# Two transformer layers with gated FFNs, stick-breaking and sparse attention

A Trainium2 kernel in Tile, and a series of changes to it. Each change is traced through the code, then its result is given.

The kernel carries 256 tokens of width 1024 through gated feed-forward blocks, a stick-breaking attention and a sparse attention with compressed, selected and window branches. `Weights` streams the matrices as numbered units: a sync-queue DMA fills a `wraw` tile, and `pump` splits it into a float32r part `hi` and a remainder `lo`, which `mm3` uses in three matmuls per product. `take()` hands the units out strictly in the order of `units`, and `done()` counts the units whose matmuls have been written. PSUM is divided into four `acc`, two `z` and two `aux` banks, while `kv_phase` returns a list `side` of small steps that run between the gate blocks of the following feed-forward. Tile derives the semaphores from the tile accesses, and slots of one tag pass on in first-write order.

## The inputs

The reference program's inputs, by name, type and shape:

~~~text
x: float32 [1, 256, 1024]
ffn1_norm: float32 [2, 1024]
ffn1_w_in: float32 [2, 1024, 5632]
ffn1_w_out: float32 [2, 2816, 1024]
mix_norm: float32 [2, 1024]
ffn2_norm: float32 [2, 1024]
ffn2_w_in: float32 [2, 1024, 5632]
ffn2_w_out: float32 [2, 2816, 1024]
sb_w_qkv: float32 [1, 1024, 3072]
sb_w_out: float32 [1, 1024, 1024]
kv_norm: float32 [1024]
nsa_w_kv: float32 [1024, 1536]
nsa_k_norm: float32 [3, 64]
cmp_pos_k: float32 [32, 64]
cmp_pos_v: float32 [32, 64]
cmp_k_w1: float32 [2048, 256]
cmp_k_w2: float32 [256, 64]
cmp_v_w1: float32 [2048, 256]
cmp_v_w2: float32 [256, 64]
nsa_w_in: float32 [1, 1024, 1072]
nsa_q_norm: float32 [1, 64]
nsa_w_out: float32 [1, 1024, 1024]
~~~

## The kernel

This version passes the check below. Parts that the changes do not touch are left out, as marked.

~~~python
from contextlib import ExitStack
import numpy as np
import concourse.bass as bass
import concourse.tile as tile
from concourse import mybir
F32 = mybir.dt.float32
R = mybir.dt.float32r
BF = mybir.dt.bfloat16
AF = mybir.ActivationFunctionType
OP = mybir.AluOpType
AX = mybir.AxisListType
PSUM = bass.MemoryType.PSUM
P = 128
S = 256
D = 1024
FF = 2816
NB = FF // 256
J1 = 6
CMP_J = 6
LOW = 100
H = 16
G = 4
DH = 64
NC_ = 15
EPS = 1e-6
NEG = -1e30
C_ID = 0
C_IND = 128
C_COS = C_IND + 2
C_SIN = C_COS + 32
C_COSC = C_SIN + 32
C_SINC = C_COSC + 16
C_SEL = C_SINC + 16
C_HH = C_SEL + 128
C_N = C_HH + 4
M_NU, M_NS, M_C, M_N = 0, 128, 256, 288
V_G = 0
V_KN = V_G + 56
V_QN = V_KN + 192
V_PK = V_QN + 64
V_PV = V_PK + 16
V_N = V_PV + 16
Q_BLOCKS = [[0, 1], [2, 3, 4], [5, 6, 7]]
Q_COLS = [304, 384, 384]
def _head(p, hh):
    return (2 * (p // 4) + hh) * 4 + p % 4
class Weights:
    def __init__(self, tc, pool, units, raws, bufs):
        self.tc, self.nc, self.pool, self.units = tc, tc.nc, pool, units
        self.raws, self.bufs = raws, bufs
        self.raw, self.hi, self.lo = {}, {}, {}
        self.on_pool = ()
        self.nl = self.ns = self.nt = self.nd = 0
    def load_part(self, j, parts):
        u = self.nl
        src = self.units[u]
        n = src.shape[-1]
        if j == 0:
            self.raw[u] = self.pool.tile([P, 1024], F32, tag="wraw", bufs=self.raws, name=f"wraw{u}")
        sl = slice(j * n // parts, (j + 1) * n // parts)
        self.nc.sync.dma_start(self.raw[u][:, sl], src[:, sl])
        if j == parts - 1:
            self.nl += 1
    def load(self):
        if self.nl < len(self.units):
            self.load_part(0, 1)
    def pump(self, slack=1, parts=1):
        u = self.ns
        if u >= len(self.units) or u >= self.nd + self.bufs - slack:
            return False
        while self.nl <= u:
            self.load()
        nc = self.nc
        n = self.units[u].shape[-1]
        hi = self.hi[u] = self.pool.tile([P, 1024], R, tag="wh", bufs=self.bufs, name=f"wh{u}")
        lo = self.lo[u] = self.pool.tile([P, 1024], R, tag="wl", bufs=self.bufs, name=f"wl{u}")
        raw = self.raw.pop(u)
        prio = self.tc.cur_priority
        self.tc.cur_priority = prio + LOW
        for j in range(parts):
            sl = slice(j * n // parts, (j + 1) * n // parts)
            nc.scalar.activation(hi[:, sl], raw[:, sl], AF.Copy)
            e = nc.gpsimd if u in self.on_pool else nc.vector
            e.tensor_tensor(lo[:, sl], raw[:, sl], hi[:, sl].bitcast(F32), op=OP.subtract)
        self.tc.cur_priority = prio
        self.ns += 1
        self.load()
        return True
    def done(self, n=1):
        self.nd += n
    def take(self):
        u = self.nt
        while self.ns < u + 1:
            assert self.pump(0)
        self.nt += 1
        return self.hi.pop(u), self.lo.pop(u)
def build(tc, ctx, a, out, stop=None):
    nc = tc.nc
    cp = ctx.enter_context(tc.tile_pool(name="cp", bufs=1))
    wp = ctx.enter_context(tc.tile_pool(name="wp", bufs=1))
    rp = ctx.enter_context(tc.tile_pool(name="rp", bufs=1))
    ps = ctx.enter_context(tc.tile_pool(name="ps", bufs=1, space=PSUM))
    def acc(name):
        return ps.tile([P, 512], F32, tag="acc", bufs=4, name=name)
    def accs(name):
        return [acc(f"{name}{i}") for i in range(2)]
    def zbank(name):
        return ps.tile([P, 512], F32, tag="z", bufs=2, name=name)
    def aux(name):
        return ps.tile([P, 512], F32, tag="aux", bufs=2, name=name)
    def mm3(o, xh, xl, wh, wl, start, stop):
        nc.tensor.matmul(o, xh, wh, start=start, stop=False, skip_group_check=True)
        nc.tensor.matmul(o, xh, wl, start=False, stop=False, skip_group_check=True)
        nc.tensor.matmul(o, xl, wh, start=False, stop=stop, skip_group_check=True)
    units = []
    def add(name, n=None):
        w = a[name]
        units.extend(w[i] for i in range(w.shape[0] if n is None else n))
    add("f1i0"), add("f1o0"), add("qkv"), add("sbo"), add("f2i0"), add("f2o0")
    add("kv")
    f1i1 = [a["f1i1"][i] for i in range(4 * NB)]
    units.extend(f1i1[:4 * CMP_J])
    add("cmp")
    units.extend(f1i1[4 * CMP_J:])
    add("f1o1"), add("nsi0"), add("nsi1")
    nso = len(units)
    add("nso"), add("f2i1"), add("f2o1")
    W = Weights(tc, wp, units, raws=5, bufs=6)
    W.on_pool = range(nso, nso + 8)
    h = rp.tile([P, 2, D], F32, name="h")
    xT = rp.tile([P, 8, S], F32, tag="hTl", bufs=2, name="xT")
    vec = cp.tile([P, V_N], F32, name="vec")
    cst = cp.tile([P, C_N], F32, name="cst")
    w2 = cp.tile([P, 2, 2, DH], F32, name="w2")
    nc.scalar.dma_start(vec[:, 0:V_KN], a["vec"][:, 0:V_KN])
# ... lines 136 to 147 left out
    mhalf = cp.tile([P, 16], F32, name="mhalf")
    nc.gpsimd.memset(mhalf, -0.5)
    identb = cp.tile([P, P], BF, name="identb")
    negU = cp.tile([P, P], R, name="negU")
    negO = cp.tile([P, P], R, name="negO")
    msb = cp.tile([P, 384], BF, name="msb")
    mns = cp.tile([P, 288], BF, name="mns")
    def consts():
        msk = rp.tile([P, 2, S], F32, tag="hg", bufs=2, name="msk").rearrange("p a b -> p (a b)")
        nc.sync.dma_start(msk[:, 0:M_N], a["msk"])
        nc.gpsimd.memset(msb, 0.0)
        nc.gpsimd.memset(negO.bitcast(F32), -1.0)
        nc.vector.tensor_copy(identb, ident)
        nc.vector.tensor_copy(negU, msk[:, M_NU:M_NU + P])
        for c in (0, 256):
            nc.vector.tensor_scalar(msb[:, c:c + P], msk[:, M_NU:M_NU + P], -NEG, None, op0=OP.mult)
        for c in (0, 128):
            nc.vector.tensor_copy(mns[:, c:c + P], msk[:, M_NS:M_NS + P])
        nc.vector.tensor_copy(mns[:, 256:288], msk[:, M_C:M_C + 32])
    def rstd_of(src_sum, n, width, name):
        v = rp.tile([P, 16], F32, tag="rsv", bufs=2, name=f"rsv_{name}")
        nc.vector.tensor_scalar(v[:, :n], src_sum, 1.0 / width, EPS, op0=OP.mult, op1=OP.add)
        return v
    class Norm:
        pass
    ssq = {}
    def square(t, hf):
        if hf == 0:
            ssq[t] = rp.tile([P, 2], F32, tag="ssq", bufs=4, name=f"ssq{nc.next_id() if hasattr(nc, 'next_id') else ''}")
        sc = rp.tile([P, 512], BF, tag="sqs", bufs=1, name="sqs")
        nc.scalar.activation(sc, h[:, t, hf * 512:(hf + 1) * 512], AF.Square, accum_out=ssq[t][:, hf:hf + 1])
    def rstd(t):
        s = rp.tile([P, 1], F32, tag="rss", bufs=4, name="rss")
        nc.vector.tensor_tensor(s, ssq[t][:, 0:1], ssq[t][:, 1:2], op=OP.add)
        nc.vector.tensor_scalar(s, s, 1.0 / D, EPS, op0=OP.mult, op1=OP.add)
        r = rp.tile([P, 3], F32, tag="rstd", bufs=6, name="rstd")
# ... lines 184 to 187 left out
    def split_h(src, t, hf, gi, dst):
        hg = rp.tile([P, 4, P], F32, tag="hg", bufs=2, name="hg")
# ... lines 190 to 195 left out
    def resid(t, hf, o, fac):
        sl = h[:, t, hf * 512:(hf + 1) * 512]
        nc.vector.scalar_tensor_tensor(sl, o, fac, sl, op0=OP.mult, op1=OP.add)
    def tsplit(t, hf, targets):
        p = aux("hTp")
        for c in range(4):
            k = (hf * 4 + c) * P
            nc.tensor.transpose(p[:, c * P:(c + 1) * P], h[:, t, k:k + P], ident)
        for gi, dst in targets:
            split_h(p.rearrange("p (c t) -> p c t", c=4), t, hf, gi, dst)
    class HT:
        def __init__(self, name):
            self.name, self.t = name, None
        def __getitem__(self, i):
            if self.t is None:
                self.t = [rp.tile([P, 8, S], R, tag=f"hT{x}", bufs=2, name=f"hT{x}_{self.name}") for x in "hl"]
            return self.t[i]
    new_hT = HT
    def tail(mm, o, fac, targets):
# ... lines 215 to 242 left out
        return rs, [lambda: tsplit(1, 0, targets), lambda: tsplit(1, 1, targets)]
    def proj_block(n, hT, first, post, o, extra=None):
        w = {}
        def piece(i, u2, t):
            if post:
                post.pop(0)()
            for u in (2 * u2, 2 * u2 + 1):
                if u not in w:
                    w[u] = W.take()
                wh, wl = w[u]
                for c in range(2):
                    k = u * 2 + c
                    mm3(o[t], hT[0][:, k, t * P:(t + 1) * P], hT[1][:, k, t * P:(t + 1) * P],
                        wh[:, c * n:(c + 1) * n], wl[:, c * n:(c + 1) * n], k == 0, k == 7)
                if t == 1:
                    W.done()
                W.pump()
        order = [(u, t) for t in range(2) for u in range(2)] if first and post else [(u, t) for u in range(2) for t in range(2)]
        return [lambda i=i, u=u, t=t: piece(i, u, t) for i, (u, t) in enumerate(order)]
# ... lines 262 to 281 left out
    def token_diag(rs):
        d = rp.tile([P, 256], F32, tag="sqs", bufs=1, name="diag")
        for t in range(2):
            nc.vector.tensor_scalar(d[:, t * P:(t + 1) * P], ident, rs[t][:, 2:3], None, op0=OP.mult)
        return d
    def token_row(d):
        p = aux("rB")
        nc.tensor.matmul(p[:, 0:256], negO.bitcast(F32), d, start=True, stop=True)
        rB = rp.tile([P, 256], F32, tag="rB", bufs=1, name="rB")
        nc.scalar.activation(rB, p[:, 0:256], AF.Copy)
        return rB
    def ffn_pool(l):
        return tc.tile_pool(name=f"ffn{l}", bufs=1)
    def ffn(l, hT, rs, post, targets, side=(), pool=None):
        side = list(side)
        with ExitStack() as es:
            fp = pool or es.enter_context(ffn_pool(l))
            gT, gs = {}, {}
            def part(j):
                i = int(j >= J1)
                if i not in gT:
                    gT[i] = [fp.tile([P, 2 * (NB - J1 if i else J1), S], R, tag=f"gT{x}{i}", bufs=1,
                                     name=f"gT{x}{i}{l}") for x in "hl"]
                return gT[i], 2 * (j - J1 * i)
            def gate(j, t, o):
                sil = fp.tile([P, 512], F32, tag="ab", bufs=2, name="sil")[:, 0:256]
                g = fp.tile([P, 256], F32, tag="g", bufs=2, name="g")
                nc.scalar.activation(sil, o[t][:, 0:256], AF.Silu, scale=rs[t][:, 0:1])
                nc.vector.scalar_tensor_tensor(g, o[t][:, 256:512], rs[t][:, 0:1], sil, op0=OP.mult, op1=OP.mult)
                gs[j, t] = g
# ... lines 312 to 322 left out
            def gate_t(j, c, o, rB):
                ab = fp.tile([P, 512], F32, tag="ab", bufs=2, name="ab")
                g = fp.tile([P, 256], F32, tag="g", bufs=2, name="g")
# ... lines 326 to 359 left out
            def mm(k, t, hf):
                wh, wl = ws[k]
                gp, c0 = part(k // 2)
                c = c0 + k % 2
                mm3(o[t][hf], gp[0][:, c, t * P:(t + 1) * P], gp[1][:, c, t * P:(t + 1) * P],
                    wh[:, hf * 512:hf * 512 + 512], wl[:, hf * 512:hf * 512 + 512], k == 0, k == 2 * NB - 1)
# ... lines 366 to 375 left out
            def last(t, hf):
                for k in range(n, n + 4):
                    mm(k, t, hf)
                    if t == 1 and hf == 1:
                        W.done()
            return tail(last, o, 0.5, targets)
    def stick(hT, rs, post, targets):
        tc.keep_in_program_order(nc.scalar.preload_act_table_set("natural_log_exp_and_others"))
        with tc.tile_pool(name="sb", bufs=1) as sp:
            oT = [sp.tile([P, 8, S], R, name="oTh"), sp.tile([P, 8, S], R, name="oTl")]
            vp = [[sp.tile([P, 2, 192], R, name=f"vp{i}{x}") for x in "hl"] for i in range(3)]
# ... lines 387 to 390 left out
            def evac(p, o):
                q = qk[p] = sp.tile([P, 2, 256], F32, tag="qk", bufs=2, name="qk")
# ... lines 393 to 403 left out
            def trans(p):
# ... lines 405 to 409 left out
                x = qkT[p] = [sp.tile([P, 512], R, tag=f"qkT{i}", bufs=2, name="qkT") for i in "hl"]
                nc.scalar.activation(x[0], ap, AF.Copy)
                nc.vector.tensor_tensor(x[1], ap, x[0].bitcast(F32), op=OP.subtract)
            def scores(p):
                zz = z[p] = [zbank(f"z{i}") for i in range(2)]
                xh, xl = qkT[p]
                for hh in range(2):
                    nc.tensor.matmul(zz[hh][:, 0:384], identb, msb, start=True, stop=False, skip_group_check=True)
                for b in range(2):
                    for i, j in ((xh, xh), (xh, xl), (xl, xh)):
                        for hh in range(2):
                            r = slice(hh * 64, hh * 64 + 64)
                            o = zz[hh][:, 0:256] if b == 0 else zz[hh][:, 256:384]
                            nc.tensor.matmul(o, i[r, 256 + b * P:256 + (b + 1) * P], j[r, b * P:256], start=False,
                                             stop=False, skip_group_check=True)
                es = []
                for hh in range(2):
                    e = sp.tile([P, 384], F32, tag="e", bufs=4, name="e")
                    nc.scalar.activation(e, zz[hh][:, 0:384], AF.Abs)
                    nc.scalar.activation(e, e, AF.Exp, scale=-1.0)
                    nc.scalar.activation(e, e, AF.Ln, bias=1.0)
                    es.append(e)
                spx[p] = []
                for hh in range(2):
                    s = sp.tile([P, 384], F32, tag="s", bufs=2, name="s")
                    nc.vector.scalar_tensor_tensor(s, zz[hh][:, 0:384], 0.0, es[hh], op0=OP.max, op1=OP.add)
                    x = [sp.tile([P, 384], R, tag=f"sp{i}", bufs=2, name="spx") for i in "hl"]
                    nc.vector.tensor_copy(x[0], s)
                    nc.vector.tensor_tensor(x[1], s, x[0].bitcast(F32), op=OP.subtract)
                    spx[p].append(x)
            def sums(p):
                wx[p] = []
                for hh in range(2):
# ... lines 443 to 447 left out
                    w = sp.tile([P, 384], F32, tag="s", bufs=2, name="w")
                    nc.scalar.activation(w, zz[:, 0:384], AF.Exp)
                    x = [sp.tile([P, 384], R, tag=f"wx{i}", bufs=2, name="wx") for i in "hl"]
# ... lines 451 to 487 left out
            def mm(k, t, hf):
                while len(ws) <= k:
                    ws.append(W.take())
                wh, wl = ws[k]
                c = hf * 512
                mm3(oo[t][hf], oT[0][:, k, t * P:(t + 1) * P], oT[1][:, k, t * P:(t + 1) * P],
                    wh[:, c:c + 512], wl[:, c:c + 512], k == 0, k == 7)
            def chunk(k):
                for t in range(2):
                    for hf in range(2):
                        mm(k, t, hf)
                W.done()
                W.pump()
# ... lines 501 to 516 left out
            def last(t, hf):
                for k in range(4 if t else 7, 8):
                    mm(k, t, hf)
                    if t == 1 and hf == 1:
                        W.done()
            return tail(last, oo, 1.0, targets)
    def kv_phase(hT, rs, post, st):
        kp = st["pool"]
        kD = st["kD"] = [kp.tile([P, G, 544], R, name=f"kD{x}") for x in "hl"]
        V = st["V"] = [kp.tile([P, 2, 2, 2, 192], R, name=f"V{x}") for x in "hl"]
        vcB = st["vcB"] = [kp.tile([64, 2, 2, P], R, name=f"vcB{x}") for x in "hl"]
        fp = st["fp"]
        ta = fp.tile([P, 2560], F32, tag="gTh1", bufs=1, name="kva")
        tb = fp.tile([P, 2560], F32, tag="gTl1", bufs=1, name="kvb")
        KC = ta[:, 0:1024].rearrange("p (t c) -> p t c", t=2)
        KR = ta[:, 1024:2048].rearrange("p (t b c) -> p t b c", t=2, b=2)
# ... lines 533 to 563 left out
        X = {}
        def k_norm():
# ... lines 566 to 568 left out
            s = sm.tile([P, 16], F32, tag="kss", bufs=1, name="kss")
            nc.vector.tensor_reduce(s, sq.rearrange("p (n d) -> p n d", d=DH), axis=AX.X, op=OP.add)
            nc.vector.tensor_scalar(s, s, 1.0 / DH, EPS, op0=OP.mult, op1=OP.add)
            r = sm.tile([P, 16], F32, tag="ksr", bufs=1, name="ksr")
# ... lines 573 to 582 left out
        def k_rope():
            for t in range(2):
                rope_on(KR[:, t, :, :].rearrange("p b (g d) -> p (b g) d", d=DH), P, 8,
                        cst[:, C_COS + 16 * t:C_COS + 16 * t + 16], cst[:, C_SIN + 16 * t:C_SIN + 16 * t + 16])
        def k_trans(ag):
            p = aux("kTp")
            for t in range(2):
                for b in range(2):
                    c = (t * 2 + b) * P
                    nc.tensor.transpose(p[:, c:c + P], KR[:, t, b, ag * P:(ag + 1) * P], ident)
            for hh in range(2):
                src = p[hh * 64:hh * 64 + 64, :].rearrange("p (t c) -> p t c", t=2)
                kv = [[x[d * 64:d * 64 + 64, 2 * ag + hh, :].rearrange("p (t c) -> p t c", t=2)[:, :, 0:256]
                       for d in range(2)] for x in kD]
                for d in range(2):
                    nc.scalar.activation(kv[0][d], src, AF.Copy)
                for d in range(2):
                    nc.vector.tensor_tensor(kv[1][d], src, kv[0][hh].bitcast(F32), op=OP.subtract)
        def c_trans(i, gp):
            p = aux("xtp")
            src = KC[:, :, i * 256 + gp * P:i * 256 + (gp + 1) * P].rearrange("p t (g d) -> p t g d", d=DH)
            for r in range(2):
                nc.vector.tensor_copy(dup[:, :, :, r, :], src)
            for g in range(2):
                for t in range(2):
                    nc.tensor.transpose(p[:, g * 256 + t * P:g * 256 + (t + 1) * P],
                                        dup[:, t, g, :, :].rearrange("p r d -> p (r d)"), ident)
            pv = p.rearrange("p (g s) -> p g s", g=2)
            nc.scalar.activation(xt[0:64, 2 * gp:2 * gp + 2, :], pv[0:64], AF.Copy)
            nc.scalar.activation(xt[64:128, 2 * gp:2 * gp + 2, 0:255], pv[64:128, :, 1:256], AF.Copy)
        def c_blocks(i):
            if i == 0:
                X["xb"] = HT("xb")
                nc.gpsimd.memset(xb, 0.0)
            v0 = V_PK if i == 0 else V_PV
            for ch in range(2):
                for g in range(G):
                    src = xt[:, g, ch * 16:ch * 16 + 240].rearrange("p (i c two) -> p c i two", c=8, two=2)[:, :, :, 0]
                    pos = vec[:, v0 + ch * 8:v0 + ch * 8 + 8].unsqueeze(2).to_broadcast([P, 8, 15])
                    nc.gpsimd.tensor_tensor(xb[:, ch * 8:ch * 8 + 8, g, 0:15], src, pos, op=OP.add)
            xv = tb[:, 1024:2048].rearrange("p (c m) -> p c m", c=16)
            hi, lo = [X["xb"][y].rearrange("p a (b c) -> p (a b) c", c=P)[:, :, i * 64:i * 64 + 64] for y in range(2)]
            nc.scalar.activation(hi, xv, AF.Copy)
            nc.vector.tensor_tensor(lo, xv, hi.bitcast(F32), op=OP.subtract)
        def c_hidden():
            o = aux("hid")
            xh, xl = [X["xb"][y].rearrange("p a b -> p (a b)") for y in range(2)]
            for u in range(8):
# ... lines 631 to 637 left out
            hid = X["hid"] = fp.tile([P, 256], F32, tag="hid", bufs=1, name="hid")
            for i in range(2):
                r = slice(i * 64, i * 64 + 64)
                nc.scalar.activation(hid[r, :], o[r, i * 256:i * 256 + 256], AF.Silu)
        def c_out():
            p = aux("hidT")
            for k in range(2):
                nc.tensor.transpose(p[:, k * P:(k + 1) * P], X["hid"][:, k * P:(k + 1) * P], ident)
            hT_ = X["hidT"] = fp.tile([P, 2, P], F32, tag="hid", bufs=1, name="hidT")
            nc.vector.tensor_copy(hT_.rearrange("p a b -> p (a b)"), p[:, 0:256])
        def c_out2():
            hT_ = X["hidT"]
            o = aux("co")
            for i in range(2):
                for k in range(2):
                    nc.tensor.matmul(o[0:64, i * 64:i * 64 + 64], hT_[:, k, i * 64:i * 64 + 64], w2[:, i, k, :],
                                     start=(k == 0), stop=(k == 1))
            co = fp.tile([64, 2, 64], F32, tag="co", bufs=1, name="co")
            nc.vector.tensor_copy(co.rearrange("p a b -> p (a b)"), o[0:64, 0:128])
            X["co"] = [co[:, 0, :], co[:, 1, :]]
        def c_key():
            co = X["co"][0]
            sq = sm.tile([64, 64], F32, tag="csq", bufs=1, name="csq")
            s = sm.tile([64, 2], F32, tag="css", bufs=1, name="css")
            nc.vector.tensor_tensor(sq, co, co, op=OP.mult)
            nc.vector.tensor_reduce(s[:, 0:1], sq, axis=AX.X, op=OP.add)
            nc.vector.tensor_scalar(s[:, 0:1], s[:, 0:1], 1.0 / DH, EPS, op0=OP.mult, op1=OP.add)
            nc.gpsimd.tensor_tensor(s[:, 1:2], s[:, 0:1], mhalf[0:64, 0:1], op=OP.pow)
            kd = X["kd"] = fp.tile([64, 2, 64], F32, tag="kd", bufs=1, name="kd")
            nc.vector.scalar_tensor_tensor(kd[:, 0, :], co, s[:, 1:2], vec[0:64, V_KN:V_KN + DH], op0=OP.mult,
                                           op1=OP.mult)
            rope_on(kd[:, 0:1, :], 64, 1, cst[0:64, C_COSC:C_COSC + 16], cst[0:64, C_SINC:C_SINC + 16])
            nc.vector.tensor_copy(kd[:, 1, :], kd[:, 0, :])
        def c_key_t():
            p = aux("kcT")
            nc.tensor.transpose(p[:, 0:64], X["kd"].rearrange("p a b -> p (a b)"), ident[0:64, 0:64])
            pv = p[:, 0:64].rearrange("p (g i) -> p g i", g=G)
            hi, lo = [x[:, :, 256:272] for x in kD]
            nc.scalar.activation(hi, pv, AF.Copy)
            nc.vector.tensor_tensor(lo, pv, hi.bitcast(F32), op=OP.subtract)
        def c_val_t():
            p = aux("vcT")
            for ag in range(2):
                nc.tensor.matmul(p[0:64, ag * 64:ag * 64 + 64], cst[0:64, C_SEL + ag * 64:C_SEL + ag * 64 + 64],
                                 X["co"][1], start=True, stop=True)
            pv = p[0:64, 0:128].rearrange("p (a d) -> p a d", a=2)
            for i in range(2):
                for hh in range(2):
                    m = cst[0:64, C_HH + 2 * i + hh:C_HH + 2 * i + hh + 1]
                    hi, lo = [x[:, :, i, hh * 64:hh * 64 + 64] for x in vcB]
                    nc.scalar.activation(hi, pv, AF.Copy, scale=m)
                    nc.vector.scalar_tensor_tensor(lo, pv, m, hi.bitcast(F32), op0=OP.mult, op1=OP.subtract)
        side = [lambda: (st["evac_last"](), c_trans(0, 0)), lambda: c_trans(0, 1), lambda: c_blocks(0), k_norm,
                lambda: c_trans(1, 0), lambda: c_trans(1, 1), lambda: c_blocks(1), k_scale,
                k_rope, lambda: k_trans(0), lambda: k_trans(1)]
        while len(side) < 2 * CMP_J - 1:
            side.append(lambda: None)
        side += [c_hidden, lambda: None, c_out, c_out2, lambda: (c_key(), c_val_t()), c_key_t]
        return side
    def rope_on(v, np_, n, c, s, eng=nc.gpsimd):
        t1 = rp.tile([P, 8, 16], F32, tag="rp1", bufs=1, name="rp1")[0:np_, 0:n, :]
        t2 = rp.tile([P, 8, 16], F32, tag="rp2", bufs=1, name="rp2")[0:np_, 0:n, :]
        cb = c.unsqueeze(1).to_broadcast([np_, n, 16])
        eng.tensor_tensor(t1, v[:, :, 0:16], cb, op=OP.mult)
        for i, j in ((0, 8), (8, 0)):
            sb = s[:, i:i + 8].unsqueeze(1).to_broadcast([np_, n, 8])
            eng.tensor_tensor(t2[:, :, i:i + 8], v[:, :, j:j + 8], sb, op=OP.mult)
        eng.tensor_tensor(v[:, :, 0:16], t1, t2, op=OP.add)
    def nsa(hT, rs, post, targets, st):
        kD, V, vcB = st["kD"], st["V"], st["vcB"]
        tc.keep_in_program_order(nc.scalar.preload_act_table_set("natural_log_exp_and_others"))
        with tc.tile_pool(name="ns", bufs=1) as sp:
            qs = sp.tile([P, H, S], R, name="qs")
            oT = new_hT("o")
            gt = sp.tile([P, 2, 48], F32, name="gt")
            gv = gt.rearrange("p t (c b r) -> p t c b r", c=8, b=2)
            qx, Pm, PT, cs, pcT, Ox = {}, {}, {}, {}, {}, {}
            heads = [(2 * sc + i, hh) for sc in range(4) for hh in range(2) for i in range(2)]
            def rsqrt_near(y, v, t):
                nc.scalar.activation(y, v, AF.Ln)
                nc.scalar.activation(y, y, AF.Exp, scale=-0.5)
                nc.vector.tensor_tensor(t, y, y, op=OP.mult)
                nc.vector.tensor_tensor(t, t, v, op=OP.mult)
                nc.vector.tensor_scalar(t, t, -0.5, 1.5, op0=OP.mult, op1=OP.add)
                nc.vector.tensor_tensor(y, y, t, op=OP.mult)
            def q_evac(b, o):
                n = 2 * len(Q_BLOCKS[b])
                q = qx[b] = sp.tile([P, 2, 6, DH], F32, tag="q", bufs=2, name="q")
                s = sp.tile([P, 3, 12], F32, tag="qstat", bufs=2, name="qstat")
                for t in range(2):
                    qv = q[:, t, 0:n, :]
                    ov = o[t][:, 0:n * DH].rearrange("p (n d) -> p n d", d=DH)
                    nc.vector.scalar_tensor_tensor(qv, ov, rs[t][:, 0:1], st["qg"].unsqueeze(1).to_broadcast([P, n, DH]),
                                                   op0=OP.mult, op1=OP.mult)
                    sq = sp.tile([P, 6, DH], F32, tag="qsq", bufs=1, name="qsq")
                    nc.scalar.activation(sq[:, 0:n, :], ov, AF.Square, scale=rs[t][:, 0:1])
                    if b == 0:
                        nc.scalar.activation(gt[:, t, :], o[t][:, 256:304], AF.Exp, scale=rs[t][:, 2:3])
                    rope_on(qv, P, n, cst[:, C_COS + 16 * t:C_COS + 16 * t + 16],
                            cst[:, C_SIN + 16 * t:C_SIN + 16 * t + 16], nc.vector)
                    nc.vector.tensor_reduce(s[:, 0, t * n:(t + 1) * n], sq[:, 0:n, :], axis=AX.X, op=OP.add)
                nc.vector.tensor_scalar(s[:, 0, 0:2 * n], s[:, 0, 0:2 * n], 1.0 / DH, EPS, op0=OP.mult, op1=OP.add)
                rsqrt_near(s[:, 1, 0:2 * n], s[:, 0, 0:2 * n], s[:, 2, 0:2 * n])
                for t in range(2):
                    qv = q[:, t, 0:n, :]
                    nc.vector.tensor_tensor(qv, qv, s[:, 1, t * n:(t + 1) * n].unsqueeze(2).to_broadcast([P, n, DH]),
                                            op=OP.mult)
                if b == 0:
                    gf = gt.rearrange("p t c -> p (t c)")
                    nc.vector.tensor_scalar(gf, gf, 1.0, None, op0=OP.add)
                    nc.vector.reciprocal(gf, gf)
                    for t in range(2):
                        gc = gt[:, t, :].rearrange("p (n r) -> p n r", r=3)[:, :, 0]
                        nc.vector.tensor_scalar(gc, gc, cst[:, C_IND + t:C_IND + t + 1], None, op0=OP.mult)
            def q_trans(b, ps_=None):
                for i, p in enumerate(Q_BLOCKS[b]):
                    if ps_ is not None and p not in ps_:
                        continue
                    a_ = aux("qTp")
                    for t in range(2):
                        nc.tensor.transpose(a_[:, t * P:(t + 1) * P],
                                            qx[b][:, t, 2 * i:2 * i + 2, :].rearrange("p n d -> p (n d)"), ident)
                    for hh in range(2):
                        r, r2 = slice(hh * 64, hh * 64 + 64), slice(64 - hh * 64, 128 - hh * 64)
                        x = qs[:, 2 * p + hh, :]
                        nc.scalar.activation(x[r], a_[r, 0:256], AF.Copy)
                        nc.vector.tensor_tensor(x[r2], a_[r, 0:256], x[r].bitcast(F32), op=OP.subtract)
            def scores(n, banks=accs):
                p, hh = heads[n]
                sc = n // 4
                if n % 4 == 0:
                    cs[sc] = sp.tile([P, 2, 4, 16], F32, tag="cs", bufs=2, name="cs")
                g = 2 * (p // 4) + hh
                q0, q1 = [qs[:, 2 * p + hh, t * P:(t + 1) * P] for t in range(2)]
                kh, kl = [x[:, g, :] for x in kD]
                sb, sa = banks("S")
                def mm(o, q, k, start=False):
                    nc.tensor.matmul(o, q, k, start=start, stop=False, skip_group_check=True)
                both = lambda k: k.rearrange("p (t c) -> p t c", t=2)[:, :, 0:256]
                sv = sb.rearrange("p (t c) -> p t c", t=2)
                mm(sa[:, 0:288], identb, mns, True)
                mm(sa[:, 0:272], q0, kh[:, 0:272])
                mm(sa[:, 0:272], q0, kl[:, 0:272])
                mm(sa[:, 272:288], q1, kh[:, 256:272])
                mm(sv, q1, both(kh), True)
                mm(sa[:, 272:288], q1, kl[:, 256:272])
                mm(sv, q1, both(kl))
                mm(sb[:, 256:512], identb, mns[:, 0:256])
                nc.scalar.activation(cs[sc][:, :, 2 * (p % 2) + hh, :], sa[:, 256:288].rearrange("p (t c) -> p t c", t=2),
                                     AF.Copy)
                nm = sp.tile([P, 3, 4], F32, tag="nm", bufs=3, name="nm")
                va = sa[:, 0:256].rearrange("p (b s) -> p b s", b=2)
                vb = sb.rearrange("p (k b s) -> p b k s", k=2, b=2)
                nc.vector.tensor_reduce(nm[:, 0, 0:2], va, axis=AX.X, op=OP.max, negate=True)
                nc.vector.tensor_reduce(nm[:, 0, 2:4], vb, axis=AX.XY, op=OP.max, negate=True)
                pr = Pm[n] = sp.tile([P, 768], F32, tag="P", bufs=3, name="P")
                for b in range(2):
                    nc.scalar.activation(pr[:, b * P:(b + 1) * P], va[:, b, :], AF.Exp, bias=nm[:, 0, b:b + 1],
                                         accum_out=nm[:, 1, b:b + 1])
                for b in range(2):
                    nc.scalar.activation(pr[:, 256 + b * 256:512 + b * 256].rearrange("p (k s) -> p k s", k=2),
                                         vb[:, b, :, :], AF.Exp, bias=nm[:, 0, 2 + b:3 + b],
                                         accum_out=nm[:, 1, 2 + b:3 + b])
                nc.vector.reciprocal(nm[:, 2, :], nm[:, 1, :])
                nc.vector.tensor_tensor(nm[:, 2, :].rearrange("p (t b) -> p t b", t=2),
                                        nm[:, 2, :].rearrange("p (t b) -> p t b", t=2), gv[:, :, p, hh, 1:3],
                                        op=OP.mult)
                for c0, w, j in ((0, 128, 0), (256, 256, 2)):
                    x = pr[:, c0:c0 + 2 * w].rearrange("p (b s) -> p b s", b=2)
                    (nc.gpsimd if j else nc.vector).tensor_tensor(
                        x, x, nm[:, 2, j:j + 2].unsqueeze(2).to_broadcast([P, 2, w]), op=OP.mult)
            def cmp_soft(sc):
                v = cs[sc].rearrange("p t n i -> p (t n) i")
                mx = sp.tile([P, 2, 8], F32, tag="cm", bufs=2, name="cm")
                nc.vector.tensor_reduce(mx[:, 0, :], v, axis=AX.X, op=OP.max)
                nc.vector.tensor_tensor(v, v, mx[:, 0, :].unsqueeze(2).to_broadcast([P, 8, 16]), op=OP.subtract)
                nc.scalar.activation(v, v, AF.Exp)
                nc.vector.tensor_reduce(mx[:, 0, :], v, axis=AX.X, op=OP.add)
                nc.vector.reciprocal(mx[:, 0, :], mx[:, 0, :])
                nc.vector.tensor_tensor(mx[:, 1, :].rearrange("p (t c b) -> p t c b", t=2, b=2),
                                        mx[:, 0, :].rearrange("p (t c b) -> p t c b", t=2, b=2),
                                        gv[:, :, 2 * sc:2 * sc + 2, :, 0], op=OP.mult)
                nc.vector.tensor_tensor(v, v, mx[:, 1, :].unsqueeze(2).to_broadcast([P, 8, 16]), op=OP.mult)
            def cmp_trans(sc):
                a_ = aux("ct")
                e = cs[sc].rearrange("p t n i -> p t (n i)")
                for t in range(2):
                    nc.tensor.transpose(a_[0:64, t * P:(t + 1) * P], e[:, t, :], ident)
                x = pcT[sc] = [sp.tile([64, 256], R, tag=f"pcT{y}", bufs=2, name="pcT") for y in "hl"]
                nc.scalar.activation(x[0], a_[0:64, 0:256], AF.Copy)
                nc.vector.tensor_tensor(x[1], a_[0:64, 0:256], x[0].bitcast(F32), op=OP.subtract)
            def ptrans(n):
                pr = Pm.pop(n)
                m, i = divmod(n, 2)
                for b in range(2):
                    if i == 0:
                        k = 2 * m + b
                        if k % 4 < 2:
                            PT[k] = [sp.tile([P, 768], R, tag=f"PT{y}", bufs=2, name="PT") for y in "hl"]
                        else:
                            PT[k] = [x.rearrange("p a b -> p (a b)")[:, (k % 2) * 768:(k % 2) * 768 + 768]
                                     for x in (hT[0], hT[1])]
                    a_ = aux("pt")
                    for c, s0 in ((0, b * P), (P, 256 + b * 256), (2 * P, 384 + b * 256)):
                        nc.tensor.transpose(a_[:, c:c + P], pr[:, s0:s0 + P], ident)
                    x = [y[:, i * 384:i * 384 + 384] for y in PT[2 * m + b]]
                    nc.scalar.activation(x[0], a_[:, 0:384], AF.Copy)
                    nc.vector.tensor_tensor(x[1], a_[:, 0:384], x[0].bitcast(F32), op=OP.subtract)
            def values(k):
                m, br = divmod(k, 2)
                sc, hh = divmod(m, 2)
                ag = sc // 2
                if k % 4 == 0:
                    Ox[sc] = zbank("O")
                o = Ox[sc].rearrange("p (i s) -> p i s", i=2)
                x = [y.rearrange("p (i s) -> p i s", i=2) for y in PT.pop(k)]
                for b in range(2):
                    c = slice(0, 256) if b == 0 else slice(256, 384)
                    v = [y[:, ag, br, b, hh * 64:hh * 64 + P] for y in V]
                    mm3(o[:, :, b * P:256], v[0], v[1], x[0][:, :, c], x[1][:, :, c], k % 4 == 0 and b == 0, False)
                if k % 4 < 3:
                    return
                for i in range(2):
                    mm3(o[:, i, :], vcB[0][:, ag, i, :], vcB[1][:, ag, i, :], pcT[sc][0], pcT[sc][1], False, True)
                hi, lo = [oT[y][:, 2 * sc:2 * sc + 2, :] for y in range(2)]
                nc.scalar.activation(hi, o, AF.Copy)
                nc.vector.tensor_tensor(lo, o, hi.bitcast(F32), op=OP.subtract)
            ob = []
            for b in range(3):
                o = accs("qp")
                ob.append(o)
                n = Q_COLS[b]
                pc = proj_block(n, hT, b == 0, post, [x[:, 0:n] for x in o])
                for i, f in enumerate(pc):
                    f()
                    if b == 1 and i == 2:
                        q_trans(0)
                    if b == 2 and i == 0:
                        scores(0, lambda x: [zbank(f"{x}{i}") for i in range(2)])
                    if b == 2 and i == 1:
                        scores(1)
                    if b == 2 and i == 2:
                        ptrans(0)
                q_evac(b, o)
            oo = None
            ws = []
            def mm(k, t, hf):
                while len(ws) <= k:
                    ws.append(W.take())
                wh, wl = ws[k]
                c = hf * 512
                mm3(oo[t][hf], oT[0][:, k, t * P:(t + 1) * P], oT[1][:, k, t * P:(t + 1) * P],
                    wh[:, c:c + 512], wl[:, c:c + 512], k == 0, k == 7)
            def chunk(k):
                for t in range(2):
                    for hf in range(2):
                        mm(k, t, hf)
                W.done()
                W.pump()
            scores(2)
            ptrans(1)
            q_trans(1)
            scores(3)
            for n in range(1, 16):
                sc = n // 4
                if n == 3:
                    q_trans(2)
                if n % 4 == 1:
                    cmp_soft(sc)
                if n % 4 == 2:
                    cmp_trans(sc)
                if n + 1 < 16:
                    ptrans(n + 1)
                if n + 3 < 16:
                    scores(n + 3)
                if n >= 13:
                    if n == 13:
                        oo = [accs("o0"), accs("o1")]
                    chunk(n - 13)
                values(n - 1)
# ... lines 918 to 923 left out
            def last(t, hf):
                for k in range(4 if t else 7, 8):
                    mm(k, t, hf)
                    if t == 1 and hf == 1:
                        W.done()
            return tail(last, oo, 1.0, targets)
    hT = new_hT("0")
    def split_x(k, n):
        hg = rp.tile([P, 2, S], F32, tag="hg", bufs=2, name="hgx")
        nc.vector.tensor_tensor(hg[:, 0:n, :], xT[:, k:k + n, :],
                                vec[:, k:k + n].unsqueeze(2).to_broadcast([P, n, S]), op=OP.mult)
        nc.scalar.activation(hT[0][:, k:k + n, :], hg[:, 0:n, :], AF.Copy)
        nc.vector.tensor_tensor(hT[1][:, k:k + n, :], hg[:, 0:n, :], hT[0][:, k:k + n, :].bitcast(F32), op=OP.subtract)
# ... lines 937 to 948 left out
    def dump():
        for t in range(2):
            nc.sync.dma_start(out[t], h[:, t, :])
    def fin(name, targets):
        return [] if stop == name else targets
# ... lines 954 to 961 left out
    with tc.tile_pool(name="kvp", bufs=1) as kp:
# ... lines 963 to 965 left out
        qg = st["qg"] = kp.tile([P, DH], F32, name="qg")
# ... lines 967 to 974 left out
def _consts():
# ... lines 976 to 986 left out
    def tables(pos):
        ang = pos.astype(np.float32)[:, None] * inv[None, :]
        co, si = np.cos(ang), np.sin(ang)
        return np.concatenate([co, co], 1), np.concatenate([-si, si], 1)
# ... lines 991 to 994 left out
    co, si = tables(np.tile(end, G))
# ... lines 996 to 1011 left out
    def w_in(w):
        v = w.reshape(4, 2, P, 2, NB, 256).transpose(4, 0, 2, 1, 3, 5)
        return cc(v).reshape(4 * NB, P, 1024)
    def rows(w, k):
        n = w.shape[1]
        u = w.shape[0] // (k * P)
        return cc(w.reshape(u, k, P, n).transpose(0, 2, 1, 3)).reshape(u, P, k * n)
# ... lines 1019 to 1049 left out
def program(nc, arrays):
    aps = {n: nc.dram_tensor("in_" + n, v.shape, F32, kind="ExternalInput").ap() for n, v in arrays.items()}
    out = nc.dram_tensor("out_h", (2, P, D), F32, kind="ExternalOutput").ap()
    with tile.TileContext(nc) as tc, ExitStack() as ctx:
        build(tc, ctx, aps, out)
def kernel(**inputs):
    import concourse.bacc as bacc
    from concourse.bass_utils import run_bass_kernel_spmd
    arrays = _layout(inputs)
    nc = bacc.Bacc("TRN2", target_bir_lowering=False, num_devices=1)
    program(nc, arrays)
    r = run_bass_kernel_spmd(nc, [{"in_" + n: v for n, v in arrays.items()}], core_ids=[0])
    return r.results[0]["out_h"].reshape(1, S, D)
~~~

## The check

Each version is built for the chip and then run in the instruction-level simulator with its race detector on. The run must end, and the outputs must be finite and agree with the reference within bounds. A version can fail by a data race (a PSUM bank conflict among them), a semaphore race, a deadlock, NaN or inf, wrong values, a read of memory that it has not written, or a refusal by the build. The simulator fills memory that was never written with NaN and refuses most reads of bytes that still belong to an earlier tile. Tile gives a tile its slot at its first write; tiles of one tag take their slots in the order in which the code first writes them, while other ready work may be reordered; a deadlock over slots is found when the kernel is built.

## Change 1, to the kernel above

~~~diff
--- before.py
+++ after.py
@@ -16,7 +16,7 @@
 FF = 2816
 NB = FF // 256
 J1 = 6
-CMP_J = 6
+CMP_J = 8
 LOW = 100
 H = 16
 G = 4
@@ -125,7 +125,7 @@
     add("f1o1"), add("nsi0"), add("nsi1")
     nso = len(units)
     add("nso"), add("f2i1"), add("f2o1")
-    W = Weights(tc, wp, units, raws=5, bufs=6)
+    W = Weights(tc, wp, units, raws=3, bufs=7)
     W.on_pool = range(nso, nso + 8)
     h = rp.tile([P, 2, D], F32, name="h")
     xT = rp.tile([P, 8, S], F32, tag="hTl", bufs=2, name="xT")
@@ -710,18 +710,20 @@
             qs = sp.tile([P, H, S], R, name="qs")
             oT = new_hT("o")
             gt = sp.tile([P, 2, 48], F32, name="gt")
+            rq = sp.tile([P, 2, H], F32, name="rq")
             gv = gt.rearrange("p t (c b r) -> p t c b r", c=8, b=2)
             qx, Pm, PT, cs, pcT, Ox = {}, {}, {}, {}, {}, {}
             heads = [(2 * sc + i, hh) for sc in range(4) for hh in range(2) for i in range(2)]
-            def rsqrt_near(y, v, t):
+            def rsqrt_near(r, y, v, t):
                 nc.scalar.activation(y, v, AF.Ln)
                 nc.scalar.activation(y, y, AF.Exp, scale=-0.5)
                 nc.vector.tensor_tensor(t, y, y, op=OP.mult)
                 nc.vector.tensor_tensor(t, t, v, op=OP.mult)
                 nc.vector.tensor_scalar(t, t, -0.5, 1.5, op0=OP.mult, op1=OP.add)
-                nc.vector.tensor_tensor(y, y, t, op=OP.mult)
+                nc.vector.tensor_tensor(r, y, t, op=OP.mult)
             def q_evac(b, o):
                 n = 2 * len(Q_BLOCKS[b])
+                h0 = 2 * Q_BLOCKS[b][0]
                 q = qx[b] = sp.tile([P, 2, 6, DH], F32, tag="q", bufs=2, name="q")
                 s = sp.tile([P, 3, 12], F32, tag="qstat", bufs=2, name="qstat")
                 for t in range(2):
@@ -737,11 +739,7 @@
                             cst[:, C_SIN + 16 * t:C_SIN + 16 * t + 16], nc.vector)
                     nc.vector.tensor_reduce(s[:, 0, t * n:(t + 1) * n], sq[:, 0:n, :], axis=AX.X, op=OP.add)
                 nc.vector.tensor_scalar(s[:, 0, 0:2 * n], s[:, 0, 0:2 * n], 1.0 / DH, EPS, op0=OP.mult, op1=OP.add)
-                rsqrt_near(s[:, 1, 0:2 * n], s[:, 0, 0:2 * n], s[:, 2, 0:2 * n])
-                for t in range(2):
-                    qv = q[:, t, 0:n, :]
-                    nc.vector.tensor_tensor(qv, qv, s[:, 1, t * n:(t + 1) * n].unsqueeze(2).to_broadcast([P, n, DH]),
-                                            op=OP.mult)
+                rsqrt_near(rq[:, :, h0:h0 + n], *[s[:, i, 0:2 * n].rearrange("p (t m) -> p t m", t=2) for i in (1, 0, 2)])
                 if b == 0:
                     gf = gt.rearrange("p t c -> p (t c)")
                     nc.vector.tensor_scalar(gf, gf, 1.0, None, op0=OP.add)
@@ -790,13 +788,17 @@
                 vb = sb.rearrange("p (k b s) -> p b k s", k=2, b=2)
                 nc.vector.tensor_reduce(nm[:, 0, 0:2], va, axis=AX.X, op=OP.max, negate=True)
                 nc.vector.tensor_reduce(nm[:, 0, 2:4], vb, axis=AX.XY, op=OP.max, negate=True)
+                r = [rq[:, t, 2 * p + hh:2 * p + hh + 1] for t in range(2)]
+                nc.vector.tensor_tensor(nm[:, 0, :].rearrange("p (t b) -> p t b", t=2),
+                                        nm[:, 0, :].rearrange("p (t b) -> p t b", t=2),
+                                        rq[:, :, 2 * p + hh].unsqueeze(2).to_broadcast([P, 2, 2]), op=OP.mult)
                 pr = Pm[n] = sp.tile([P, 768], F32, tag="P", bufs=3, name="P")
                 for b in range(2):
-                    nc.scalar.activation(pr[:, b * P:(b + 1) * P], va[:, b, :], AF.Exp, bias=nm[:, 0, b:b + 1],
+                    nc.scalar.activation(pr[:, b * P:(b + 1) * P], va[:, b, :], AF.Exp, bias=nm[:, 0, b:b + 1], scale=r[0],
                                          accum_out=nm[:, 1, b:b + 1])
                 for b in range(2):
                     nc.scalar.activation(pr[:, 256 + b * 256:512 + b * 256].rearrange("p (k s) -> p k s", k=2),
-                                         vb[:, b, :, :], AF.Exp, bias=nm[:, 0, 2 + b:3 + b],
+                                         vb[:, b, :, :], AF.Exp, bias=nm[:, 0, 2 + b:3 + b], scale=r[1],
                                          accum_out=nm[:, 1, 2 + b:3 + b])
                 nc.vector.reciprocal(nm[:, 2, :], nm[:, 1, :])
                 nc.vector.tensor_tensor(nm[:, 2, :].rearrange("p (t b) -> p t b", t=2),
@@ -811,6 +813,8 @@
                 mx = sp.tile([P, 2, 8], F32, tag="cm", bufs=2, name="cm")
                 nc.vector.tensor_reduce(mx[:, 0, :], v, axis=AX.X, op=OP.max)
                 nc.vector.tensor_tensor(v, v, mx[:, 0, :].unsqueeze(2).to_broadcast([P, 8, 16]), op=OP.subtract)
+                nc.vector.tensor_tensor(cs[sc], cs[sc], rq[:, :, 4 * sc:4 * sc + 4].unsqueeze(3).to_broadcast([P, 2, 4, 16]),
+                                        op=OP.mult)
                 nc.scalar.activation(v, v, AF.Exp)
                 nc.vector.tensor_reduce(mx[:, 0, :], v, axis=AX.X, op=OP.add)
                 nc.vector.reciprocal(mx[:, 0, :], mx[:, 0, :])
~~~

The change sets `CMP_J` to 8, trades two `wraw` buffers for one more `wh`/`wl` pair, and moves the query scale from `q` into `rq`, applied in `scores` and `cmp_soft`. Two things are to be checked: whether every softmax path applies the `rq` column of its own head and token half, and whether `c_hidden` still meets the `cmp` units in the order of `units`.

`q_evac(b)` fills `rq[:, :, h0:h0 + n]` with `n` of 4, 6 and 6: columns 0–3, 4–9 and 10–15. `q_trans` stores a head at `qs[:, 2 * p + hh, :]`, the same index. In `scores`, `va` comes from `q0` and has `scale=r[0]`, `vb` comes from `q1` and has `scale=r[1]`, and `nm[:, 0, :]`, split as `(t b)`, is multiplied by the same two columns. The factor is positive, so each exponent still peaks at zero. `cmp_soft` multiplies by `rq[:, :, 4 * sc:4 * sc + 4]` after its subtraction; `cs[sc]` is indexed `2 * (p % 2) + hh`, which is that head within the four. The old multiply already stood after the rope, and the score matmuls are linear in the query, so the scale can be applied to the scores instead.

`units` now has 32 `f1i1` units before `cmp`, which is eight gate blocks of four. `2 * CMP_J - 1` is 15, so four empty entries bring `c_hidden` to the second entry of block 7, after exactly those units. The weight tiles number 3 + 7 + 7 = 17, as 5 + 6 + 6 did, and with three `wraw` slots a load of unit u waits for the reads of unit u − 3, whose own load comes earlier.

Verdict: it passes the check.

Result: the version passed the check.

## Change 2, on top of change 1

~~~diff
--- before.py
+++ after.py
@@ -16,7 +16,7 @@
 FF = 2816
 NB = FF // 256
 J1 = 6
-CMP_J = 8
+CMP_J = 6
 LOW = 100
 H = 16
 G = 4
@@ -690,9 +690,9 @@
         side = [lambda: (st["evac_last"](), c_trans(0, 0)), lambda: c_trans(0, 1), lambda: c_blocks(0), k_norm,
                 lambda: c_trans(1, 0), lambda: c_trans(1, 1), lambda: c_blocks(1), k_scale,
                 k_rope, lambda: k_trans(0), lambda: k_trans(1)]
-        while len(side) < 2 * CMP_J - 1:
+        while len(side) < 15:
             side.append(lambda: None)
-        side += [c_hidden, lambda: None, c_out, c_out2, lambda: (c_key(), c_val_t()), c_key_t]
+        side += [c_hidden, lambda: None, c_out, c_out2, c_key, c_key_t, c_val_t]
         return side
     def rope_on(v, np_, n, c, s, eng=nc.gpsimd):
         t1 = rp.tile([P, 8, 16], F32, tag="rp1", bufs=1, name="rp1")[0:np_, 0:n, :]
~~~

The change sets `CMP_J` back to 6, pads `side` to a fixed 15 entries, and gives `c_key`, `c_key_t` and `c_val_t` an entry each. Two things are to be checked: whether the `cmp` units stand in `units` where `c_hidden` and the gate blocks around it take them, and whether all 22 entries of `side` run before `nsa` reads `kD` and `vcB`.

With `CMP_J` at 6, `units.extend(f1i1[:4 * CMP_J])` places 24 units before `cmp`, enough for gate blocks 0 to 5 at four units each. `4 * CMP_J` units and `2 * CMP_J - 1` entries belong together, with two entries to a block: `cmp` is next in line at entry 11. The padding, however, is now the literal 15, so `c_hidden` is entry 15, the second one of block 7.

`take()` returns `self.hi.pop(u)` for the running count `self.nt` and knows no names. Blocks 6 and 7 come first and take eight units, all of `cmp`, as their gate weights. `c_hidden`, with `for u in range(8):`, then receives `f1i1[24:32]`. From block 8 on the order is right again. The assertion in `take()` tests counts and not which matrix a unit belongs to, so it does not fire.

The list has 15 + 7 = 22 entries, two for each of the `NB` = 11 blocks, so `kD` and `vcB` are filled before `nsa` reads them. Their compressed part comes from the wrong weights, as do two gate blocks, and the output is wrong.

Verdict: it gives wrong values.

Result: the version gave wrong values.

~~~text
output 0 (1, 256, 1024): relative error 5.026e-01 (under 2e-2 is asked for); farthest at (0, 252, 554): -24.22405242919922 for 31.153139114379883
~~~

## Change 3, on top of change 1

~~~diff
--- before.py
+++ after.py
@@ -49,7 +49,6 @@
         self.tc, self.nc, self.pool, self.units = tc, tc.nc, pool, units
         self.raws, self.bufs = raws, bufs
         self.raw, self.hi, self.lo = {}, {}, {}
-        self.on_pool = ()
         self.nl = self.ns = self.nt = self.nd = 0
     def load_part(self, j, parts):
         u = self.nl
@@ -80,8 +79,7 @@
         for j in range(parts):
             sl = slice(j * n // parts, (j + 1) * n // parts)
             nc.scalar.activation(hi[:, sl], raw[:, sl], AF.Copy)
-            e = nc.gpsimd if u in self.on_pool else nc.vector
-            e.tensor_tensor(lo[:, sl], raw[:, sl], hi[:, sl].bitcast(F32), op=OP.subtract)
+            nc.vector.tensor_tensor(lo[:, sl], raw[:, sl], hi[:, sl].bitcast(F32), op=OP.subtract)
         self.tc.cur_priority = prio
         self.ns += 1
         self.load()
@@ -122,11 +120,8 @@
     units.extend(f1i1[:4 * CMP_J])
     add("cmp")
     units.extend(f1i1[4 * CMP_J:])
-    add("f1o1"), add("nsi0"), add("nsi1")
-    nso = len(units)
-    add("nso"), add("f2i1"), add("f2o1")
+    add("f1o1"), add("nsi0"), add("nsi1"), add("nso"), add("f2i1"), add("f2o1")
     W = Weights(tc, wp, units, raws=3, bufs=7)
-    W.on_pool = range(nso, nso + 8)
     h = rp.tile([P, 2, D], F32, name="h")
     xT = rp.tile([P, 8, S], F32, tag="hTl", bufs=2, name="xT")
     vec = cp.tile([P, V_N], F32, name="vec")
@@ -643,10 +638,8 @@
             p = aux("hidT")
             for k in range(2):
                 nc.tensor.transpose(p[:, k * P:(k + 1) * P], X["hid"][:, k * P:(k + 1) * P], ident)
-            hT_ = X["hidT"] = fp.tile([P, 2, P], F32, tag="hid", bufs=1, name="hidT")
+            hT_ = fp.tile([P, 2, P], F32, tag="hid", bufs=1, name="hidT")
             nc.vector.tensor_copy(hT_.rearrange("p a b -> p (a b)"), p[:, 0:256])
-        def c_out2():
-            hT_ = X["hidT"]
             o = aux("co")
             for i in range(2):
                 for k in range(2):
@@ -690,9 +683,9 @@
         side = [lambda: (st["evac_last"](), c_trans(0, 0)), lambda: c_trans(0, 1), lambda: c_blocks(0), k_norm,
                 lambda: c_trans(1, 0), lambda: c_trans(1, 1), lambda: c_blocks(1), k_scale,
                 k_rope, lambda: k_trans(0), lambda: k_trans(1)]
-        while len(side) < 2 * CMP_J - 1:
+        while len(side) < 15:
             side.append(lambda: None)
-        side += [c_hidden, lambda: None, c_out, c_out2, lambda: (c_key(), c_val_t()), c_key_t]
+        side += [c_hidden, lambda: None, c_out, c_key, c_key_t, c_val_t]
         return side
     def rope_on(v, np_, n, c, s, eng=nc.gpsimd):
         t1 = rp.tile([P, 8, 16], F32, tag="rp1", bufs=1, name="rp1")[0:np_, 0:n, :]
@@ -872,17 +865,24 @@
                 ob.append(o)
                 n = Q_COLS[b]
                 pc = proj_block(n, hT, b == 0, post, [x[:, 0:n] for x in o])
-                for i, f in enumerate(pc):
-                    f()
-                    if b == 1 and i == 2:
-                        q_trans(0)
-                    if b == 2 and i == 0:
-                        scores(0, lambda x: [zbank(f"{x}{i}") for i in range(2)])
-                    if b == 2 and i == 1:
-                        scores(1)
-                    if b == 2 and i == 2:
-                        ptrans(0)
-                q_evac(b, o)
+                if b == 0:
+                    for f in pc:
+                        f()
+                    q_evac(0, o)
+                elif b == 1:
+                    for f in pc:
+                        f()
+                    q_evac(1, o)
+                    q_trans(0)
+                    scores(0)
+                else:
+                    pc[0]()
+                    pc[1]()
+                    scores(1)
+                    pc[2]()
+                    ptrans(0)
+                    pc[3]()
+                    q_evac(2, o)
             oo = None
             ws = []
             def mm(k, t, hf):
~~~

The change drops `on_pool`, merges `c_out2` into `c_out`, splits the last `side` entries, and moves `scores(0)` after `q_evac(1)` onto the default `accs` banks. Two things are to be checked: whether the four `acc` slots free in first-write order across `qp` and `S`, and whether the `hidT` tile takes the single `hid` slot only after the transposes have read `X["hid"]`.

The `acc` tiles are first written in this order: two `qp` for block 0, two for block 1, two `S` of `scores(0)`, two `qp` for block 2, two `S` of `scores(1)`. With four slots, `scores(0)` takes those of block 0, read by `q_evac(0)`. Block 2 takes those of block 1, read by `q_evac(1)`, which stands before `scores(0)`. `pc[0]` and `pc[1]` write both `qp` tiles of block 2 before `scores(1)`, which reuses the banks that `scores(0)` has reduced and exponentiated. `scores(2)` follows `q_evac(2)`. Every wait points to earlier code, so no circle forms.

In `c_out` the two transposes read `X["hid"]` into `p`. The `hidT` tile gets the `hid` slot at its first write, the `tensor_copy` from `p`, which needs both transposes finished anyway. `X["hid"]` has no later reader.

`c_hidden` stays at entry 15, equal to `2 * CMP_J - 1` for `CMP_J` = 8, and the list has 21 entries. The `lo` subtraction has the same operands on the vector engine.

Verdict: it passes the check.

Result: the version passed the check.

## Change 4, on top of change 1

~~~diff
--- before.py
+++ after.py
@@ -690,9 +690,9 @@
         side = [lambda: (st["evac_last"](), c_trans(0, 0)), lambda: c_trans(0, 1), lambda: c_blocks(0), k_norm,
                 lambda: c_trans(1, 0), lambda: c_trans(1, 1), lambda: c_blocks(1), k_scale,
                 k_rope, lambda: k_trans(0), lambda: k_trans(1)]
-        while len(side) < 2 * CMP_J - 1:
+        while len(side) < 15:
             side.append(lambda: None)
-        side += [c_hidden, lambda: None, c_out, c_out2, lambda: (c_key(), c_val_t()), c_key_t]
+        side += [c_hidden, lambda: None, c_out, c_out2, c_key, c_key_t, c_val_t]
         return side
     def rope_on(v, np_, n, c, s, eng=nc.gpsimd):
         t1 = rp.tile([P, 8, 16], F32, tag="rp1", bufs=1, name="rp1")[0:np_, 0:n, :]
~~~

The change writes the padding length of `side` as 15 and splits the joint `c_key` and `c_val_t` entry, so that `c_key`, `c_key_t` and `c_val_t` each have one. Two things are to be checked: whether `c_hidden` keeps the entry at which `W.take()` returns the `cmp` units, and whether `c_val_t`, now last, still runs and fills `vcB` before `values` reads it.

In the version it starts from, `CMP_J` is 8, so `2 * CMP_J - 1` is already 15. The literal gives the same padding: 11 listed entries, four empty ones, and `c_hidden` at index 15. `units` has 32 `f1i1` units before `cmp`, four for each of blocks 0 to 7, and two entries belong to a block. Index 15 is the second entry of block 7, so the next eight units from `W.take()` are those of `cmp`.

The entries after it are an empty one, `c_out`, `c_out2`, `c_key`, `c_key_t` and `c_val_t`, at indices 16 to 21. That makes 22, exactly two for each of the `NB` = 11 gate blocks. `c_val_t` reads `X["co"][1]`, a view of the single `co` tile that `c_out2` wrote and `c_key` only read. Its loops over `i` and `hh` write every column of both `vcB` tiles. `values` reads `vcB` in `nsa`, later in the code, and Tile makes those matmuls wait for the writes.

Verdict: it passes the check.

Result: the version passed the check.

## Change 5, on top of change 4

~~~diff
--- before.py
+++ after.py
@@ -798,7 +798,7 @@
                                          accum_out=nm[:, 1, b:b + 1])
                 for b in range(2):
                     nc.scalar.activation(pr[:, 256 + b * 256:512 + b * 256].rearrange("p (k s) -> p k s", k=2),
-                                         vb[:, b, :, :], AF.Exp, bias=nm[:, 0, 2 + b:3 + b], scale=r[1],
+                                         vb[:, b, :, :], AF.Exp, bias=nm[:, 0, 2 + b:3 + b],
                                          accum_out=nm[:, 1, 2 + b:3 + b])
                 nc.vector.reciprocal(nm[:, 2, :], nm[:, 1, :])
                 nc.vector.tensor_tensor(nm[:, 2, :].rearrange("p (t b) -> p t b", t=2),
@@ -813,8 +813,6 @@
                 mx = sp.tile([P, 2, 8], F32, tag="cm", bufs=2, name="cm")
                 nc.vector.tensor_reduce(mx[:, 0, :], v, axis=AX.X, op=OP.max)
                 nc.vector.tensor_tensor(v, v, mx[:, 0, :].unsqueeze(2).to_broadcast([P, 8, 16]), op=OP.subtract)
-                nc.vector.tensor_tensor(cs[sc], cs[sc], rq[:, :, 4 * sc:4 * sc + 4].unsqueeze(3).to_broadcast([P, 2, 4, 16]),
-                                        op=OP.mult)
                 nc.scalar.activation(v, v, AF.Exp)
                 nc.vector.tensor_reduce(mx[:, 0, :], v, axis=AX.X, op=OP.add)
                 nc.vector.reciprocal(mx[:, 0, :], mx[:, 0, :])
~~~

The change removes `scale=r[1]` from the second pair of `AF.Exp` activations in `scores`, and the multiply of `cs[sc]` by `rq` in `cmp_soft`. Two things are to be checked: whether the bias in `nm[:, 0, 2:4]` and the scores in `vb` carry the same factor, and whether `cs[sc]` holds normalised scores when `cmp_soft` takes its exponential.

`tensor_reduce` with `negate=True` leaves −max of the raw scores in `nm[:, 0, :]`, and the next multiply turns it into −r·max, with r from `rq`. The Trainium skill's page "ScalarE: Activation LUTs" gives an activation as `func(scale * in + bias)`. For `va` the exponent is r·x − r·max, at most zero apart from rounding. For `vb`, with no scale, it is x − r·max, and at the maximum that is (1 − r)·max.

A raw score is 1/r times the normalised one, so for long queries, where r is well below one, a positive maximum makes this exponent large and positive. Nothing in the code keeps it below 88.7, above which a float32 exponential is Inf. The `AF.Exp` over `vb[:, b, :, :]` writes Inf into `pr` and its sum; the reciprocal is then 0, and Inf times 0 gives NaN.

`cs[sc]` holds raw differences in `cmp_soft`, a second fault: those softmax weights are wrong. They stay finite, since the subtraction keeps `v` at or below zero, and `scores(0)` comes before any `cmp_soft`, so the overflow is met first.

Verdict: it produces NaN or inf.

Result: the version produced NaN or inf.

~~~text
NonfiniteError: dt.float32@S0_8326_set:[[512, 128], [256, 2], [1, 128]]_acted has 3965 nonfinite elements, 12.1002197265625%
~~~
